# Second FFN head: new interleaving of the Winograd input preparation with the plain steps on ScalarE and VectorE

A Trainium2 kernel in raw Bass, reviewed for correctness before it was run.

## The reference

~~~python
import jax, jax.numpy as jnp
from jax import lax
import numpy as np
D_MODEL = 1024
BATCH = 1
SEQ = 512
DEPTH = 1
HEAD_DIM = 64
N_HEADS_SB = 8
N_HEADS_FOX = 8
D_SB = N_HEADS_SB * HEAD_DIM
D_FOX = N_HEADS_FOX * HEAD_DIM
D_MIX = D_SB + D_FOX
D_IN = 3 * D_SB + 3 * D_FOX + N_HEADS_FOX
D_FF = 2816
D_PLE = 256
BLOCK_Q = 128
EPS = 1e-6
FFN_RES_WEIGHT = 0.5
FORGET_BIAS_INIT = 3.0
kernel_name = "hybrid_stickbreak_fox_macaron_block"
def rms_norm(x, g):
    xf = x.astype(jnp.float32)
    y = xf * lax.rsqrt(jnp.mean(xf * xf, axis=-1, keepdims=True) + EPS)
    return (y * g.astype(jnp.float32)).astype(x.dtype)
def swiglu(h, w_gate, w_up, w_down):
    return (jax.nn.silu(h @ w_gate) * (h @ w_up)) @ w_down
def split_heads(t, n_heads):
    b, s, _ = t.shape
    return t.reshape(b, s, n_heads, HEAD_DIM).transpose(0, 2, 1, 3)
def merge_heads(t):
    b, h, s, d = t.shape
    return t.transpose(0, 2, 1, 3).reshape(b, s, h * d)
def stick_breaking_block(q_blk, k_pre, v_pre, q_start):
    n_q = q_blk.shape[2]
    n_k = k_pre.shape[2]
    z = jnp.einsum('bhqd,bhkd->bhqk', q_blk.astype(jnp.float32), k_pre.astype(jnp.float32)) * (HEAD_DIM ** -0.5)
    t_idx = q_start + jnp.arange(n_q)[:, None]
    s_idx = jnp.arange(n_k)[None, :]
    causal = s_idx < t_idx
    log_1m_beta = jnp.where(causal, jax.nn.log_sigmoid(-z), 0.0)
    tail = lax.cumsum(log_1m_beta, axis=3, reverse=True) - log_1m_beta
    a = jnp.where(causal, jnp.exp(jax.nn.log_sigmoid(z) + tail), 0.0)
    return jnp.einsum('bhqk,bhkd->bhqd', a, v_pre.astype(jnp.float32))
def forgetting_block(q_blk, k_pre, v_pre, fcum_q, fcum_k, q_start):
    n_q = q_blk.shape[2]
    n_k = k_pre.shape[2]
    logits = jnp.einsum('bhqd,bhkd->bhqk', q_blk.astype(jnp.float32), k_pre.astype(jnp.float32)) * (HEAD_DIM ** -0.5)
    logits = logits + fcum_q[..., :, None] - fcum_k[..., None, :]
    t_idx = q_start + jnp.arange(n_q)[:, None]
    s_idx = jnp.arange(n_k)[None, :]
    logits = jnp.where(s_idx <= t_idx, logits, -jnp.inf)
    w = jax.nn.softmax(logits, axis=-1)
    return jnp.einsum('bhqk,bhkd->bhqd', w, v_pre.astype(jnp.float32))
def token_mixer(h, w_in, b_forget, sb_group_g, fox_group_g, w_out):
    b, s, _ = h.shape
    proj = h @ w_in
    o = np.cumsum([0, D_SB, D_SB, D_SB, D_FOX, D_FOX, D_FOX, N_HEADS_FOX])
    q_sb = split_heads(proj[..., o[0]:o[1]], N_HEADS_SB)
    k_sb = split_heads(proj[..., o[1]:o[2]], N_HEADS_SB)
    v_sb = split_heads(proj[..., o[2]:o[3]], N_HEADS_SB)
    q_fx = split_heads(proj[..., o[3]:o[4]], N_HEADS_FOX)
    k_fx = split_heads(proj[..., o[4]:o[5]], N_HEADS_FOX)
    v_fx = split_heads(proj[..., o[5]:o[6]], N_HEADS_FOX)
    f_logit = proj[..., o[6]:o[7]].astype(jnp.float32) + b_forget.astype(jnp.float32)
    fcum = lax.cumsum(jax.nn.log_sigmoid(f_logit), axis=1).transpose(0, 2, 1)
    outs_sb, outs_fx = [], []
    for i in range(s // BLOCK_Q):
        s0 = i * BLOCK_Q
        s1 = s0 + BLOCK_Q
        outs_sb.append(stick_breaking_block(q_sb[:, :, s0:s1], k_sb[:, :, :s1], v_sb[:, :, :s1], s0))
        outs_fx.append(forgetting_block(q_fx[:, :, s0:s1], k_fx[:, :, :s1], v_fx[:, :, :s1],
                                        fcum[:, :, s0:s1], fcum[:, :, :s1], s0))
    o_sb = merge_heads(jnp.concatenate(outs_sb, axis=2))
    o_fx = merge_heads(jnp.concatenate(outs_fx, axis=2))
    merged = jnp.concatenate([rms_norm(o_sb, sb_group_g), rms_norm(o_fx, fox_group_g)], axis=-1)
    return merged.astype(h.dtype) @ w_out
def setup_inputs(seed: int = 0) -> dict:
    key = jax.random.key(seed)
    ks = iter(jax.random.split(key, 32))
    def dense(shape, fan_in):
        return jax.random.normal(next(ks), (DEPTH,) + shape, jnp.float32) * (fan_in ** -0.5)
    def gain(dim):
        return 1.0 + 0.02 * jax.random.normal(next(ks), (DEPTH, dim), jnp.float32)
    inp = {}
    inp["x"] = jax.random.normal(next(ks), (BATCH, SEQ, D_MODEL), jnp.float32)
    inp["p"] = jax.random.normal(next(ks), (DEPTH, BATCH, SEQ, D_PLE), jnp.float32)
    inp["ffn1_pre_g"] = gain(D_MODEL)
    inp["ffn1_w_gate"] = dense((D_MODEL, D_FF), D_MODEL)
    inp["ffn1_w_up"] = dense((D_MODEL, D_FF), D_MODEL)
    inp["ffn1_w_down"] = dense((D_FF, D_MODEL), D_FF)
    inp["ffn1_post_g"] = gain(D_MODEL)
    inp["mix_pre_g"] = gain(D_MODEL)
    inp["w_in"] = dense((D_MODEL, D_IN), D_MODEL)
    inp["b_forget"] = FORGET_BIAS_INIT + 0.5 * jax.random.normal(next(ks), (DEPTH, N_HEADS_FOX), jnp.float32)
    inp["sb_group_g"] = gain(D_SB)
    inp["fox_group_g"] = gain(D_FOX)
    inp["w_out"] = dense((D_MIX, D_MODEL), D_MIX)
    inp["mix_post_g"] = gain(D_MODEL)
    inp["ffn2_pre_g"] = gain(D_MODEL)
    inp["ffn2_w_gate"] = dense((D_MODEL, D_FF), D_MODEL)
    inp["ffn2_w_up"] = dense((D_MODEL, D_FF), D_MODEL)
    inp["ffn2_w_down"] = dense((D_FF, D_MODEL), D_FF)
    inp["ffn2_post_g"] = gain(D_MODEL)
    inp["ple_pre_g"] = gain(D_MODEL)
    inp["w_ple_gate"] = dense((D_MODEL, D_MODEL), D_MODEL)
    inp["w_ple_proj"] = dense((D_PLE, D_MODEL), D_PLE)
    inp["ple_post_g"] = gain(D_MODEL)
    return inp
def reference(x, p, ffn1_pre_g, ffn1_w_gate, ffn1_w_up, ffn1_w_down, ffn1_post_g,
              mix_pre_g, w_in, b_forget, sb_group_g, fox_group_g, w_out, mix_post_g,
              ffn2_pre_g, ffn2_w_gate, ffn2_w_up, ffn2_w_down, ffn2_post_g,
              ple_pre_g, w_ple_gate, w_ple_proj, ple_post_g):
    for i in range(DEPTH):
        f1 = swiglu(rms_norm(x, ffn1_pre_g[i]), ffn1_w_gate[i], ffn1_w_up[i], ffn1_w_down[i])
        x = x + FFN_RES_WEIGHT * rms_norm(f1, ffn1_post_g[i])
        m = token_mixer(rms_norm(x, mix_pre_g[i]), w_in[i], b_forget[i],
                        sb_group_g[i], fox_group_g[i], w_out[i])
        x = x + rms_norm(m, mix_post_g[i])
        f2 = swiglu(rms_norm(x, ffn2_pre_g[i]), ffn2_w_gate[i], ffn2_w_up[i], ffn2_w_down[i])
        x = x + FFN_RES_WEIGHT * rms_norm(f2, ffn2_post_g[i])
        gate = jax.nn.sigmoid(rms_norm(x, ple_pre_g[i]) @ w_ple_gate[i])
        e = gate * (p[i] @ w_ple_proj[i])
        x = x + rms_norm(e, ple_post_g[i])
    return x
_drawn_inputs = setup_inputs
def setup_inputs(seed=0):
    import zlib
    import numpy as np
    out = dict(_drawn_inputs(seed))
    spreads = {}
    factors = {'ffn1_pre_g': 3.938,
     'ffn1_post_g': 5.565,
     'mix_pre_g': 3.333,
     'sb_group_g': 23.919,
     'fox_group_g': 24.442,
     'mix_post_g': 12.32,
     'ffn2_pre_g': 24.019,
     'ffn2_post_g': 37.685,
     'ple_pre_g': 33.9,
     'ple_post_g': 24.111}
    for name, (base, spread) in spreads.items():
        noise = np.random.default_rng([zlib.crc32(name.encode()), seed]).standard_normal(out[name].shape)
        drawn = base * np.exp(spread * noise) if base else spread * noise
        out[name] = __import__('jax').numpy.asarray(drawn.astype(out[name].dtype))
    for name, factor in factors.items():
        out[name] = (out[name] * factor).astype(out[name].dtype)
    return out
~~~

## The kernel before

This version passed the check below.

Parts that the change does not touch are left out, as marked.

~~~python
import concourse.bass as bass
from concourse import mybir
from contextlib import ExitStack
P = 128
SEQ = 512
D = 1024
DC = D // P
FF = 2816
FC = FF // P
HEADS = 8
HD = 64
TILES = HEADS // 2
D_PLE = 256
TB = SEQ // P
EPS = 1e-6
MASKED = -1e30
GAINS = [("ffn1_pre_g", 8), ("ffn1_post_g", 8), ("mix_pre_g", 8), ("sb_group_g", 4), ("fox_group_g", 4),
         ("mix_post_g", 8), ("ffn2_pre_g", 8), ("ffn2_post_g", 8), ("ple_pre_g", 8)]
GAIN_AT = {}
GAIN_ROWS = 0
for _name, _rows in GAINS:
    GAIN_AT[_name] = GAIN_ROWS
    GAIN_ROWS += _rows
SLOTS = 4
STEP_UNITS = 8
STEPS = FC // 2
PLAIN = 3
UP_UNITS = PLAIN * STEP_UNITS
FAST = STEPS - PLAIN
BLOCKS = 7
DOWN_UNITS = 2 * FC
TILE_UNITS = 12
PARTS = DC
PAIR_UNITS = 3
OUT_UNITS = PARTS + PAIR_UNITS * (DC // 2)
EARLY = 6
TAIL_STEPS = 2
BODY_STEPS = STEPS - TAIL_STEPS
TAIL_UNITS = 4 * TAIL_STEPS
PLE_UNITS = 20
U_UP = [0, UP_UNITS + DOWN_UNITS + TILES * TILE_UNITS + OUT_UNITS]
U_DOWN = [u + UP_UNITS for u in U_UP]
U_MIX = U_DOWN[0] + DOWN_UNITS
U_OUT = U_MIX + TILES * TILE_UNITS
U_PAIR = U_OUT + PARTS
PAIR_ORDER = [(0, 0), (1, 0), (0, 1), (0, 2), (1, 1), (1, 2), (2, 0), (2, 1), (2, 2), (3, 0), (3, 1), (3, 2)]
UNITS = U_DOWN[1] + DOWN_UNITS
K_G1, K_T1, K_T2, K_T3, K_G2, K_T4, K_U2 = range(BLOCKS)
SUM_T1, SUM_T3, SUM_T2, SUM_T4 = range(1, 5)
BLOCK_SUM = {K_T1: SUM_T1, K_T2: SUM_T2, K_T3: SUM_T3, K_T4: SUM_T4}
RAW_G1, RAW_U1, RAW_U2, RAW_G2 = range(4)
BLOCK_RAW = [RAW_G1, RAW_G1, RAW_G1, RAW_U1, RAW_G2, RAW_G1, RAW_U2]
BLOCK_BANK = [0, 1, 3, 2, 0, 2, 1]
RING = [0, 1, 2, 3, 4, 5, 1, 2, 0, 3, 4, 1, 2, 5]
RING_FREE = [18, 20, 22, 24, 22, 24]
X_SUM = [4, 9, 11, 10, 8, 8, 12]
X_PARTS = 8 + 4 + BLOCKS
# ... lines 58 to 62 left out
ALIAS_ROW = 28
HID_ROWS = [(36, 38), (18, 42)]
def ple_low_row(i):
    return i + (20 if i < 16 else 24)
MIX_PAIRS = [(3, 4), (2, 5), (0, 1)]
MIX_FIRST = [(2, 0), (2, 1), (2, 2), (3, 0), (3, 1), (3, 2), (0, 2), (0, 1), (1, 2), (0, 0), (1, 0), (1, 1)]
MIX_BANK = [0, 1, 7, 4, 6, 5]
Z_AT = {0: (0, 0, 512), 3: (1, 0, 128), 1: (1, 128, 384), 2: (2, 0, 256)}
Z_BANKS = [[0], [3, 1], [2]]
Z_W = [512, 512, 256]
Z_COLS = sum(Z_W)
PART_BANKS = [[(4,), (7, 4), (4,)], [(7,), (4, 0), (1,)]]
PART_AT = [[(0,), (1, 2), (3,)], [(4,), (5, 6), (7,)]]
PART_ROW = [2, 3, 4, 5, 6, 7, 0, 1]
EVICTED = PARTS - 2
T_PART = [2, 5]
BANK4_FREE = {2: 1, 3: 3, 5: 4}
L_AT = {3: (0, 0, 512), 2: (1, 0, 384), 0: (1, 384, 128), 1: (2, 0, 256)}
PROJ_BANK = [5, 6, 7, 4] * 2
GATE_BANK = [5, 6, 7, 4] * 2
XT_BANK = [1, 2, 3, 0] * 2
LAST_COLS = [slice(0, 256), slice(256, 512)]
LAST_BANK = 5
HALVES = [slice(0, 256), slice(256, 512)]
X_PIECES = [(0, 1), (1, 2), (2, 4), (4, 6), (6, 8)]
X_PIECE = [i for i, (first, end) in enumerate(X_PIECES) for _ in range(first, end)]
N_FFN1_PRE, N_FFN1_POST, N_MIX_PRE, N_SB, N_FOX, N_MIX_POST, N_FFN2_PRE, N_FFN2_POST, N_PLE_PRE = range(9)
SQ_AT = [0, 8, 17, 25, 29, 33, 42, 50, 59, 67]
ADD_AT = [0, 7, 12, 19, 23, 27, 32, 39, 44, 51]
SUM_AT = [0, 1, 3, 4, 5, 6, 8, 9, 11, 12]
HALVED = [N_FFN1_POST, N_FFN2_POST]
ORDER = [range(8), [4, 5, 6, 7, 0, 1, 2, 3], range(8), range(8)]
FIRST_THREE = [(0, 0), (0, 1), (1, 0)]
SECOND_AHEAD = [(), (), (0,), (1, 2), (3,), (4,), (5, 6), (7,)]
# ... lines 97 to 102 left out
def build(nc, t, out):
    f32, f32r = mybir.dt.float32, mybir.dt.float32r
    ALU, ACT, AX = mybir.AluOpType, mybir.ActivationFunctionType, mybir.AxisListType.X
    MUL, ADD, SUB, MAX, MIN = ALU.mult, ALU.add, ALU.subtract, ALU.max, ALU.min
    def ds(start, size):
        return bass.ds(start, size)
    with ExitStack() as ctx:
        def sb(name, shape, dt=f32):
            return ctx.enter_context(nc.sbuf_tensor(name, shape, dt))
        def sem(name):
            return ctx.enter_context(nc.semaphore(name))
# ... lines 114 to 150 left out
        TOK = [slice(0, 2 * P), slice(2 * P, SEQ)]
# ... lines 152 to 195 left out
        bank = [ctx.enter_context(nc.psum_tensor(f"bank{i}", [P, SEQ], f32)) for i in range(8)]
        Z, O_BANK, G_BANK, L_BANKS, T_BANK = bank[0:3], bank[3], bank[4], [bank[5], bank[6]], bank[7]
        LAST_Y = [bank[7], bank[2]]
        PT_BANKS = [L_BANKS[1], L_BANKS[0], T_BANK]
# ... lines 200 to 425 left out
            pool.wait_ge(zeroed, n[0])
            def select(m, sign, op, fill, base=0):
                return pool.affine_select(out=m, in_=m, compare_op=op, fill=fill, base=base,
                                          pattern=[[-sign, m.shape[-1]]], channel_multiplier=sign)
            select(ident[:, :], 1, ALU.not_equal, 1.0).then_inc(consts, 1)
            select(const_in[:, 0, :], 1, ALU.not_equal, 1.0).then_inc(consts, 1)
            select(const_in[:, 1, :], 1, ALU.is_ge, 0.0).then_inc(consts, 1)
            for i in range(2):
                select(const_in[:, 3 + i, :], -1, ALU.is_gt, MASKED).then_inc(consts, 1)
                select(const_in[:, 5 + i, :], 1, ALU.is_ge, MASKED).then_inc(consts, 1)
            pool.wait_ge(w_used, U_DOWN[0] + 4 * (BODY_STEPS - 1))
            pool.memset(plain(f4[:, :]), 0.0).then_inc(f4_zero, 1)
            pool.wait_ge(f4_zero, 1)
            done = 0
            for hh in range(2):
                first = HD * (1 - hh)
                low, high = (slice(first + 32 * i, first + 32 * i + 32) for i in range(2))
                for block, value in ((k_low[hh][others[hh], :], 0.0), (q_aug[hh][low, :], 0.0), (k_aug[hh][low, :], 1.0),
                                     (q_aug[hh][high, :], 1.0), (k_aug[hh][high, :], 0.0)):
                    if done:
                        pool.wait_ge(pad_zero, done)
                    pool.memset(plain(block), value).then_inc(pad_zero, 1)
                    done += 1
            pool.wait_ge(pad_zero, 10)
            pool.memset(plain(wf_r), 0.0).then_inc(wf_zero, 1)
        CONSTS, IDENT = 10, 4
        def gate_bank(r, c):
            return bank[LAST_BANK if c.start else GATE_BANK[r]]
        def w_slot(p, slot, first, size=P):
            return w_r[:, p, slot, first:first + size]
        def v_source(kind):
            return (T_BANK, O_BANK)[kind][:, :].rearrange("p (s h d) -> p s h d", s=TB, h=2)
        @block.scalar
        def _(act):
            def split_hi(u, slot, after=None):
                if after is not None:
                    act.wait_ge(w_used, after)
                if isinstance(u, int):
                    act.wait_ge(raw_loaded[slot], 16 * (u // SLOTS + 1))
                    if U_MIX <= u < U_MIX + TILE_UNITS:
                        act.wait_ge(raw_loaded_2nd[slot], 16 * ((u - U_MIX) // SLOTS + 1))
                else:
                    act.wait_ge(raw_loaded[slot], u)
                act.activation(w_slot(0, slot, 0, 4 * P), w_raw[:, slot, :], ACT.Copy).then_inc(w_hi, 1)
            def ahead(base, i, stride, j):
                slot = (base + j) % SLOTS
                if isinstance(i, int):
                    u = base + stride * i + j
                    if u + SLOTS < UNITS:
                        split_hi(u + SLOTS, u % SLOTS, after=u + 1)
                else:
                    split_hi(16 * ((base + j) // SLOTS + 2) + i * (4 * stride), slot, after=base + j + 1 + stride * i)
            def squares(n, k, src, c=slice(0, SEQ)):
                if k >= 2:
                    act.wait_ge(added, ADD_AT[n] + max(1, k - 2))
                act.activation(sq[:, k % 2, c], src, ACT.Square).then_inc(squared, 1)
            def factor(n, slot, s_bank, count, half=0, c=slice(0, SEQ)):
                act.wait_ge(summed, SUM_AT[n] + half + 1)
                act.activation(rms[:, slot, c], s_bank[:, c], ACT.Ln, bias=eps_col[:, :], scale=1.0 / count).then_inc(ln_done, 1)
                act.wait_ge(ln_done, SUM_AT[n] + half + 1)
                act.activation(rms[:, slot, c], rms[:, slot, c], ACT.Exp, scale=-0.5).then_inc(rms_ready, 1)
            def factor_halves(n, banks):
                for h, c in enumerate(HALVES):
                    factor(n, 0, banks[h], D, h, c)
            def prep(stage, n, gain, used, between=None):
                g = GAIN_AT[gain]
                if used:
                    act.wait_ge(w_used, used)
                for i, k in enumerate(ORDER[stage]):
                    for h, c in enumerate(HALVES if i == 0 else (slice(0, SEQ),)):
                        act.wait_ge(x_ready, updated(stage, 0) - 1 + h if i == 0 else updated(stage, i))
                        act.activation(xg[:, 0, k, c], xT[:, k, c], ACT.Copy, scale=gains[:, g + k:g + k + 1]).then_inc(xg_hi, 1)
                    squares(n, i, xT[:, k, :])
                    if between:
                        between(i)
            def block_split_hi(f, q, k):
                n = BLOCKS * q + k
                before = ring_before(n)
                place = RING[n % len(RING)]
                if before is None:
                    act.wait_ge(w_used, U_UP[f] + RING_FREE[place])
                else:
                    act.wait_ge(block_used, BLOCKS * FAST * f + before + 1)
                if k in BLOCK_SUM:
                    act.wait_ge(block_sum, 4 * (FAST * f + q) + BLOCK_SUM[k])
                else:
                    act.wait_ge(block_loaded[q % 2][BLOCK_RAW[k]], 16 * (FAST // 2 * f + q // 2 + 1))
                act.activation(ring[0][place], raw_set[q % 2][BLOCK_RAW[k]], ACT.Copy).then_inc(block_hi, 1)
            def x_hi(f, j):
                act.wait_ge(x_sum, 12 * f + X_SUM[j])
                act.activation(xc[0][j], x_src[j], ACT.Copy).then_inc(xc_hi, 1)
            def hid_split_hi(f, s, slot):
                act.activation(hid[slot][0], hidden_f[:, ds(2 * s, 2), :], ACT.Copy).then_inc(hid_hi, 1)
            def up(f, pre_bank):
                n = N_FFN1_PRE if f == 0 else N_FFN2_PRE
                def split(u):
                    split_hi(U_UP[f] + u, u % SLOTS, after=U_UP[f] + u - SLOTS + 1)
                def hidden(s):
                    for a in range(2):
                        act.wait_ge(gate_out, 2 * (PLAIN * f + s) + a + 1)
                        act.activation(plain_tmp[a], plain_tmp[a], ACT.Silu).then_inc(silu_done, 1)
                if f == 0:
                    split(10)
                    factor(n, 0, pre_bank, D)
                    split(11)
                    hidden(0)
                    for u in range(12, 20):
                        split(u)
                        for j in {13: (0,), 16: (1,), 17: (2, 3), 18: (4, 5), 19: (6,)}.get(u, ()):
                            x_hi(f, j)
                    hidden(1)
                    split(20)
                    split(21)
                else:
                    split(12)
                    factor(n, 0, pre_bank, D)
                    split(13)
                    split(14)
                    x_hi(f, 0)
                    split(15)
                    hidden(0)
                    for u in range(16, 20):
                        split(u)
                        for j in {17: (1,), 18: (2, 3), 19: (4, 5)}.get(u, ()):
                            x_hi(f, j)
                    hidden(1)
                    split(20)
                    x_hi(f, 6)
                    split(21)
                block_split_hi(f, 0, K_G1)
                split(22)
                split(23)
                block_split_hi(f, 0, K_T1)
                block_split_hi(f, 0, K_T2)
                for q in range(FAST):
                    par, at = q % 2, FAST * f + q
                    last = q == FAST - 1
                    used = BLOCKS * at
                    block_split_hi(f, q, K_T3)
                    if q == 0:
                        hidden(2)
                    else:
                        act.wait_ge(gate2_done, at)
                        act.activation(sil[1 - par][:, 1, :], sil[1 - par][:, 1, :], ACT.Silu).then_inc(silu2_done, 1)
                    block_split_hi(f, q, K_G2)
                    act.wait_ge(block_used, used + K_G1 + 1)
                    if q >= 2:
                        act.wait_ge(fast_h, at - 1)
                    elif q == 1:
                        act.wait_ge(h_f, 2 * PLAIN * (f + 1))
                    act.activation(sil[par][:, 0, :], bank[4 * (1 - par)][:, :], ACT.Copy).then_inc(g1_copied, 1)
                    block_split_hi(f, q, K_T4)
                    block_split_hi(f, q, K_U2)
                    if not last:
                        block_split_hi(f, q + 1, K_G1)
                        block_split_hi(f, q + 1, K_T1)
                    else:
                        act.wait_ge(block_lo, BLOCKS * (FAST * f + FAST - 1))
                        act.wait_ge(h_f, 2 * PLAIN * f + 2)
                        hid_split_hi(f, 0, 0)
                        for i in range(2):
                            act.wait_ge(block_used, used + K_T3 + 1)
                            split_hi(U_DOWN[f] + i, i)
                    act.wait_ge(u_done, at + 1)
                    act.wait_ge(block_used, used + K_G2 + 1)
                    act.activation(sil[par][:, 0, :], bank[4 * (1 - par)][:, :], ACT.Silu).then_inc(silu1_done, 1)
                    if not last:
                        block_split_hi(f, q + 1, K_T2)
                act.wait_ge(gate2_done, FAST * (f + 1))
                act.activation(sil[1][:, 1, :], sil[1][:, 1, :], ACT.Silu).then_inc(silu2_done, 1)
                act.wait_ge(block_used, BLOCKS * FAST * (f + 1))
                for i in range(2, 4):
                    split_hi(U_DOWN[f] + i, i)
            def e_copy(r):
                act.wait_ge(e_done, r + 1)
                half, b = divmod(r, TB)
                act.activation(e_tok[TB * half + b], bank[PROJ_BANK[r]][:, :], ACT.Copy).then_inc(e_copied, 1)
            def split_ple(i, slot, used):
                act.wait_ge(w_used, used)
                act.wait_ge(ple_loaded[slot], 8 * (i - slot) + 16)
                act.activation(ple_row(0, i), ple_raw[slot].unsqueeze(1), ACT.Copy).then_inc(ple_hi, 1)
            def down(f):
                n = N_FFN1_POST if f == 0 else N_FFN2_POST
                base = U_DOWN[f] + 4 * BODY_STEPS
                act.preload_act_table_set("natural_log_exp_and_others")
                def step(s, slot):
                    act.wait_ge(w_used, U_DOWN[f] + 4 * s)
                    hid_split_hi(f, s + 1, slot)
                    if f == 1:
                        for i in range(2):
                            split_ple(2 * s - 2 + i, i, U_DOWN[f] + 4 * s)
                    for j in range(4):
                        ahead(U_DOWN[f], s, 4, j)
                act.wait_ge(fast_h, FAST * (f + 1))
                hid_split_hi(f, 1, 1)
                for j in range(4):
                    ahead(U_DOWN[f], 0, 4, j)
                with act.Fori(0, BODY_STEPS // 2) as s2:
                    step(2 * s2 + 1, 0)
                    step(2 * s2 + 2, 1)
                act.wait_ge(w_used, base)
                hid_split_hi(f, STEPS - 1, 0)
                if f == 1:
                    for i in range(2):
                        split_ple(2 * BODY_STEPS - 2 + i, i, base)
                    act.wait_ge(p_loaded, 16)
                    for c in range(2):
                        act.activation(pT_r[0][:, c, :], pT[:, c, :], ACT.Copy).then_inc(p_hi, 1)
                for j in range(4):
                    ahead(base, 0, 4, j)
                for m in range(4):
                    if m == 3:
                        act.wait_ge(w_used, base + 4)
                    else:
                        act.wait_ge(y_done, 6 * f + m + 1)
                    squares(n, m, bank[m + 4][:, :])
                for j in range(4, 7):
                    ahead(base, 0, 4, j)
                if f == 1:
                    for i in range(2):
                        split_ple(PLE_UNITS - 2 + i, i, base + 6)
                for m in range(4, 8):
                    if m == 7:
                        act.wait_ge(w_used, base + 8)
                        for h, c in enumerate(HALVES):
                            squares(n, 7, bank[3][:, c], c)
                    else:
                        act.wait_ge(y_done, 6 * f + m)
                        squares(n, m, bank[m - 4][:, :])
                ahead(base, 0, 4, 7)
                if f == 1:
                    act.wait_ge(w_lo, UNITS)
                    e_copy(0)
                factor_halves(n, (bank[4], bank[7]))
            def qk_split(tile, kind):
                first = isinstance(tile, int) and tile == 0
                act.wait_ge(hold_ready, (2, 4)[kind] if first else 6 * tile + 3 * kind)
                q, k, cq = ((q_both, k_twice, 0), (qf_both, kf_twice, 3))[kind]
                for hh in range(2):
                    act.activation(q[hh][halves[hh], :], hold[halves[hh], cq, :], ACT.Copy).then_inc(qk_hi, 1)
                    act.activation(k[hh][halves[hh], :], hold[halves[hh], cq + 1, :], ACT.Copy).then_inc(qk_hi, 1)
            def v_split(tile, kind):
                act.wait_ge(v_t, 2 * tile + kind + 1)
                act.activation(v_r[kind][:, :, :, 0, :], v_source(kind), ACT.Copy).then_inc(v_hi, 1)
            def softplus(hd):
                for b in range(3):
                    e = el[:, 512 * b:512 * b + Z_W[b]]
                    act.wait_ge(z_done, 3 * hd + b + 1)
# ... lines 674 to 909 left out
        def _(dve):
# ... lines 911 to 944 left out
                    dve.wait_ge(xg_hi, 9 * stage + h if i == 0 else x_at(stage, i))
                    dve.scalar_tensor_tensor(xg[:, 1, k, c], xT[:, k, c], gains[:, g + k:g + k + 1],
                                             plain(xg[:, 0, k, c]), MUL, SUB).then_inc(xg_lo, 1)
            def into_x(stage, n, gain, source, pre_gain, between=None):
                g = GAIN_AT[gain]
                def update(i, at, c=slice(0, SEQ)):
                    m = ORDER[stage][i]
                    tmp = gu[2 + i % 2][:, c]
                    dve.scalar_tensor_tensor(tmp, source(m)[:, c], gains[:, g + m:g + m + 1], rms[:, 0, c], MUL, MUL)\
                       .then_inc(y_scaled, 1)
                    if i > 1:
                        low(stage, i - 1, pre_gain)
                    dve.wait_ge(y_scaled, at)
                    if stage == 1 and c.start == 0:
                        dve.wait_ge(x_loaded[X_PIECE[m]], 16)
                    dve.tensor_tensor(xT[:, m, c], xT[:, m, c], tmp, ADD).then_inc(x_ready, 1)
                for h, c in enumerate(HALVES):
                    dve.wait_ge(rms_ready, SUM_AT[n] + h + 1)
                    update(0, 9 * (stage - 1) + h + 1, c)
                low(stage, 0, pre_gain)
                for i in range(1, DC):
                    update(i, 9 * (stage - 1) + i + 2)
                    add(n + 1, i - 1)
                    if between:
                        between(i - 1)
                low(stage, DC - 1, pre_gain)
                add(n + 1, DC - 1)
                if between:
                    between(DC - 1)
            def early(base, stride):
                def between(k):
                    if k >= 2:
                        ahead(base, 0, stride, k - 2)
                return between
            def block_split_lo(f, q, k):
                n = BLOCKS * q + k
                place = RING[n % len(RING)]
                dve.wait_ge(block_hi, BLOCKS * FAST * f + n + 1)
                dve.tensor_tensor(ring[1][place], raw_set[q % 2][BLOCK_RAW[k]], plain(ring[0][place]), SUB).then_inc(block_lo, 1)
            def add_block(f, q, into, other, loaded):
                raw = raw_set[q % 2]
                dve.wait_ge(block_loaded[q % 2][loaded], 16 * (FAST // 2 * f + q // 2 + 1))
                dve.tensor_tensor(raw[into], raw[into], raw[other], ADD).then_inc(block_sum, 1)
            def make_t1(f, q):
                dve.wait_ge(block_lo, BLOCKS * (FAST * f + q) + K_G1 + 1)
                add_block(f, q, RAW_G1, RAW_U1, RAW_U1)
            def make_t3(f, q):
                dve.wait_ge(block_sum, 4 * (FAST * f + q) + SUM_T1)
                add_block(f, q, RAW_U1, RAW_U2, RAW_U2)
            def make_t2(f, q):
                dve.wait_ge(block_lo, BLOCKS * (FAST * f + q) + K_T1 + 1)
                add_block(f, q, RAW_G1, RAW_U2, RAW_U2)
            def make_t4(f, q):
                dve.wait_ge(block_lo, BLOCKS * (FAST * f + q) + K_G2 + 1)
                add_block(f, q, RAW_G1, RAW_G2, RAW_G2)
            def x_part(f, i):
                at = 12 * f
                if i < DC:
                    g = GAIN_AT[("ffn1_pre_g", "ffn2_pre_g")[f]]
                    dve.scalar_tensor_tensor(xn[:, i, :], xT[:, i, :], gains[:, g + i:g + i + 1], rms[:, 0, :],
                                             MUL, MUL).then_inc(x_sum, 1)
                elif i == DC:
                    dve.wait_ge(x_sum, at + DC)
                    dve.tensor_tensor(xs[K_T1], xn[:, 4:8, TOK[1]], xn[:, 0:4, TOK[1]], SUB).then_inc(x_sum, 1)
                elif i == DC + 1:
                    dve.tensor_tensor(xs[K_T3], xn[:, 0:4, TOK[0]], xn[:, 0:4, TOK[1]], SUB).then_inc(x_sum, 1)
                elif i == DC + 2:
                    dve.wait_ge(x_sum, at + DC + 1)
                    dve.tensor_tensor(xs[K_T2], xs[K_T1], xn[:, 0:4, TOK[0]], ADD).then_inc(x_sum, 1)
                elif i == DC + 3:
                    dve.wait_ge(x_sum, at + DC + 3)
                    dve.tensor_tensor(xs[K_U2], xs[K_T2], xn[:, 4:8, TOK[0]], SUB).then_inc(x_sum, 1)
                else:
                    j = i - DC - 4
                    dve.wait_ge(xc_hi, BLOCKS * f + j + 1)
                    dve.tensor_tensor(xc[1][j], x_src[j], plain(xc[0][j]), SUB).then_inc(xc_lo, 1)
            def hid_split_lo(f, s, slot):
                dve.wait_ge(hid_hi, STEPS * f + 1 + s)
                dve.tensor_tensor(hid[slot][1], hidden_f[:, ds(2 * s, 2), :], plain(hid[slot][0]), SUB).then_inc(hid_lo, 1)
            def up(f):
                n = N_FFN1_PRE if f == 0 else N_FFN2_PRE
                def split(u):
                    lo_of(U_UP[f] + u + 1, u % SLOTS)
                def plain_out(s):
                    banks = bank[4 * (s % 2):4 * (s % 2) + 4]
                    done = U_UP[f] + STEP_UNITS + STEP_UNITS * s
                    if s == 0 and f == 1:
                        done += 4
                    dve.wait_ge(w_used, done)
                    for a in range(2):
                        dve.tensor_tensor(plain_tmp[a], banks[a][:, :], rms[:, 0, :], MUL).then_inc(gate_out, 1)
                    for a in range(2):
                        dve.scalar_tensor_tensor(plain_tmp[2 + a], banks[2 + a][:, :], -1.0, rms[:, 0, :], MUL, MUL)\
                           .then_inc(up_out, 1)
                    for a in range(2):
                        at = 2 * (PLAIN * f + s) + a + 1
                        dve.wait_ge(silu_done, at)
                        dve.wait_ge(up_out, at)
                        dve.tensor_tensor(hidden_f[:, 2 * s + a, :], plain_tmp[a], plain_tmp[2 + a], MUL).then_inc(h_f, 1)
                if f == 0:
                    split(10)
                    split(11)
                    dve.wait_ge(rms_ready, SUM_AT[n] + 1)
                    dve.wait_ge(const_hi, 1)
                    x_part(f, 0)
                    x_part(f, 1)
                    plain_out(0)
                    for u in range(12, 20):
                        split(u)
                        for i in range(2):
                            x_part(f, 2 * (u - 11) + i)
                    plain_out(1)
                    split(20)
                    x_part(f, 18)
                    split(21)
                else:
                    for u in range(12, 16):
                        split(u)
                        if u == 12:
                            dve.wait_ge(rms_ready, SUM_AT[n] + 1)
                        for i in range(2):
                            x_part(f, 2 * (u - 12) + i)
                    plain_out(0)
                    for u in range(16, 20):
                        split(u)
                        for i in range(2):
                            x_part(f, 2 * (u - 12) + i)
                    plain_out(1)
                    split(20)
                    x_part(f, 16)
                    x_part(f, 17)
                    split(21)
                    x_part(f, 18)
                block_split_lo(f, 0, K_G1)
                make_t1(f, 0)
                split(22)
                make_t3(f, 0)
                split(23)
                block_split_lo(f, 0, K_T1)
                make_t2(f, 0)
                block_split_lo(f, 0, K_T2)
                def tokens(ap):
                    return ap.rearrange("p t (a n) -> p t a n", a=2)
                def up1(q):
                    at, banks = FAST * f + q, bank[4 * (1 - q % 2):4 * (1 - q % 2) + 4]
                    dve.wait_ge(block_used, BLOCKS * at + K_U2 + 1)
                    dve.wait_ge(gate2_done, at + 1)
                    u = nup[q % 2][:, 0, :]
                    dve.tensor_tensor(u, banks[1][:, :], u, ADD).then_inc(up1_done, 1)
                def fast_hidden(q):
                    at = FAST * f + q
                    dve.wait_ge(silu1_done, at + 1)
                    dve.wait_ge(silu2_done, at + 1)
                    dve.wait_ge(up1_done, at + 1)
                    s = PLAIN + q
                    out = hidden_f[:, 2 * s:2 * s + 2, :].rearrange("p a (t n) -> p t a n", t=2)
                    dve.tensor_tensor(out, tokens(sil[q % 2]), tokens(nup[q % 2]), MUL).then_inc(fast_h, 1)
                for q in range(FAST):
                    at, banks = FAST * f + q, bank[4 * (1 - q % 2):4 * (1 - q % 2) + 4]
                    used = BLOCKS * at
                    last = q == FAST - 1
                    u, up2 = (nup[q % 2][:, i, :] for i in range(2))
                    if q == 0:
                        block_split_lo(f, q, K_T3)
                        plain_out(2)
                    else:
                        up1(q - 1)
                        block_split_lo(f, q, K_T3)
                    block_split_lo(f, q, K_G2)
                    make_t4(f, q)
                    if q:
                        fast_hidden(q - 1)
                    block_split_lo(f, q, K_T4)
                    block_split_lo(f, q, K_U2)
                    dve.wait_ge(block_used, used + K_T2 + 1)
                    dve.wait_ge(g1_copied, at + 1)
                    dve.tensor_tensor(u, sil[q % 2][:, 0, :], banks[3][:, :], SUB).then_inc(u_done, 1)
                    if not last:
                        block_split_lo(f, q + 1, K_G1)
                    else:
                        hid_split_lo(f, 0, 0)
                    dve.wait_ge(block_used, used + K_T3 + 1)
                    dve.wait_ge(u_done, at + 1)
                    dve.tensor_tensor(up2, banks[2][:, :], u, ADD).then_inc(t_done, 1)
                    dve.wait_ge(t_done, at + 1)
                    dve.tensor_tensor(up2, banks[1][:, :], up2, ADD).then_inc(up2_done, 1)
                    if not last:
                        make_t1(f, q + 1)
                        make_t3(f, q + 1)
                        block_split_lo(f, q + 1, K_T1)
                        make_t2(f, q + 1)
                    else:
                        for i in range(2):
                            lo_of(U_DOWN[f] + i + 1, i)
                    dve.wait_ge(block_used, used + K_T4 + 1)
                    dve.tensor_tensor(sil[q % 2][:, 1, :], banks[2][:, :], u, ADD).then_inc(gate2_done, 1)
                    if not last:
                        block_split_lo(f, q + 1, K_T2)
                up1(FAST - 1)
                fast_hidden(FAST - 1)
                for i in range(2, 4):
                    lo_of(U_DOWN[f] + i + 1, i)
            def ple_lo_row(i, slot):
                dve.wait_ge(ple_hi, i + 1)
                dve.tensor_tensor(ple_row(1, i), ple_raw[slot].unsqueeze(1), plain(ple_row(0, i)), SUB).then_inc(ple_lo, 1)
            def down(f):
                n = N_FFN1_POST if f == 0 else N_FFN2_POST
                base = U_DOWN[f] + 4 * BODY_STEPS
                def step(s, slot):
                    hid_split_lo(f, s + 1, slot)
                    if f == 1:
                        for i in range(2):
                            ple_lo_row(2 * s - 2 + i, i)
                    for j in range(4):
                        ahead(U_DOWN[f], s, 4, j)
                hid_split_lo(f, 1, 1)
                for j in range(4):
                    ahead(U_DOWN[f], 0, 4, j)
                with dve.Fori(0, BODY_STEPS // 2) as s2:
                    step(2 * s2 + 1, 0)
                    step(2 * s2 + 2, 1)
                hid_split_lo(f, STEPS - 1, 0)
                if f == 1:
                    for i in range(2):
                        ple_lo_row(2 * BODY_STEPS - 2 + i, i)
                    for c in range(2):
                        dve.wait_ge(p_hi, c + 1)
                        dve.tensor_tensor(pT_r[1][:, c, :], pT[:, c, :], plain(pT_r[0][:, c, :]), SUB).then_inc(p_lo, 1)
                for j in range(4):
                    ahead(base, 0, 4, j)
                for m in range(4):
                    add(n, m)
                    if m == 0:
                        dve.wait_ge(squared, SQ_AT[n] + 1)
                    dve.tensor_copy(y_low[:, m, :], bank[m + 4][:, :]).then_inc(y_copied, 1)
                for j in range(4, 7):
                    ahead(base, 0, 4, j)
                if f == 1:
                    for i in range(2):
                        ple_lo_row(PLE_UNITS - 2 + i, i)
                for m in range(4, 6):
                    add(n, m)
                add_last_two(n)
                ahead(base, 0, 4, 7)
            def hold_tile_column(c, src, held=hold_ready):
                scale = HD ** -0.5 if c in (0, 3) else 1.0
                dve.scalar_tensor_tensor(hold[:, c, :], src, scale, rms[:, 0, :], MUL, MUL).then_inc(held, 1)
            def qk_split(tile, kind):
                q, k, low, cq = ((q_both, k_twice, k_low, 0), (qf_both, kf_twice, k_aug, 3))[kind]
                for hh in range(2):
# ... lines 1195 to 1491 left out
        def _(pe):
# ... lines 1493 to 1961 left out
            for r in range(4, 8):
                pe.wait_ge(sig_done, r - 3)
                for c in LAST_COLS if r == 2 * TB - 1 else (slice(0, SEQ),):
                    if c.start:
                        pe.wait_ge(sig_done, 5)
                    for k in range(DC):
                        gate(r, k, c)
                for x in {5: (4, 5), 7: (6, 7)}.get(r, ()):
                    pe.wait_ge(out_ready, x - 3)
                    x_transpose(x)
NAMES = ["ffn1_w_gate", "ffn1_w_up", "ffn1_w_down", "w_in", "b_forget", "w_out", "ffn2_w_gate", "ffn2_w_up", "ffn2_w_down",
         "w_ple_gate", "w_ple_proj", "ple_post_g"]
def kernel(**inputs):
# ... lines 1975 to 1983 left out
    for name, array in laid_out.items():
        arrays[f"in_{name}"] = np.ascontiguousarray(array)
        tensors[name] = nc.dram_tensor(f"in_{name}", arrays[f"in_{name}"].shape, mybir.dt.float32, kind="ExternalInput").ap()
    out = nc.dram_tensor("out_x", (1, SEQ, D), mybir.dt.float32, kind="ExternalOutput").ap()
# ... lines 1988 to 1991 left out
~~~

## The change

The change starts the activation side of the seven-product fast path sooner in the second FFN. VectorE now builds all eight normalised chunks and the four sums and differences during weight units 12 to 15, before it evacuates the first plain step. ScalarE follows with the high-part copies one or two units earlier, so the low-part subtractions can be spread over units 16 to 21. The set of operations, their per-semaphore order and the arithmetic are meant to stay the same.

~~~diff
--- before.py
+++ after.py
@@ -542,16 +542,16 @@
                     split(13)
                     split(14)
                     x_hi(f, 0)
                     split(15)
+                    x_hi(f, 1)
                     hidden(0)
                     for u in range(16, 20):
                         split(u)
-                        for j in {17: (1,), 18: (2, 3), 19: (4, 5)}.get(u, ()):
+                        for j in {16: (2,), 17: (3,), 18: (4, 5), 19: (6,)}.get(u, ()):
                             x_hi(f, j)
                     hidden(1)
                     split(20)
-                    x_hi(f, 6)
                     split(21)
                 block_split_hi(f, 0, K_G1)
                 split(22)
                 split(23)
@@ -1061,18 +1061,22 @@
                     for u in range(12, 16):
                         split(u)
                         if u == 12:
                             dve.wait_ge(rms_ready, SUM_AT[n] + 1)
-                        for i in range(2):
-                            x_part(f, 2 * (u - 12) + i)
+                        for i in range(3):
+                            x_part(f, 3 * (u - 12) + i)
                     plain_out(0)
-                    for u in range(16, 20):
-                        split(u)
-                        for i in range(2):
-                            x_part(f, 2 * (u - 12) + i)
+                    split(16)
+                    x_part(f, 12)
+                    split(17)
+                    x_part(f, 13)
+                    x_part(f, 14)
+                    split(18)
+                    x_part(f, 15)
+                    split(19)
+                    x_part(f, 16)
                     plain_out(1)
                     split(20)
-                    x_part(f, 16)
                     x_part(f, 17)
                     split(21)
                     x_part(f, 18)
                 block_split_lo(f, 0, K_G1)
~~~

## The check

The check is the build for the chip, then a run in the instruction-level simulator with its race detector on. The run must end, and the outputs must be finite and agree with the reference within bounds. The ways it can end:

A. it passes
B. a data race: two accesses to the same memory (SBUF, PSUM or DRAM) that nothing orders, a PSUM bank conflict among them
C. a semaphore race: a wait that different increments can meet, or an increment or clear that is not ordered with a wait and can change what the wait sees
D. deadlock or hang: instructions wait on each other for ever, whether the build finds the cycle, the simulator stops, or the run times out
E. NaN or inf turns up in an output or on the way
F. wrong values: finite, but they differ from the reference by more than the check allows
G. a read of memory that was never written or still holds another tile's data, or an access out of bounds
H. the build refuses the kernel: no space, an operand or instruction that the hardware rules do not allow, or a check of the builder such as low-precision accumulation
I. the chip stops the program with an error

## The review, before the run

Only the `f == 1` branches of the two `up` functions change, so the risks are lost or doubled pieces, a ScalarE/VectorE wait cycle, and a write that moved ahead of a wait protecting its memory.

**Coverage and counts.**
- `x_part(f, 3 * (u - 12) + i)` over u = 12..15 gives parts 0–11. Then come 12; 13, 14; 15; 16; 17; 18. All 19 parts appear once, in order.
- ScalarE issues `x_hi` 0 after split 14, 1 after 15, 2 after 16, 3 after 17, 4 and 5 after 18, and 6 after 19. That is seven, in order.
- `x_sum`, `xc_hi` and `xc_lo` therefore keep their meaning at every count. `w_hi`, `w_lo`, `gate_out`, `silu_done` and `h_f` also keep their own order.

**ScalarE waits** (`12 * f + X_SUM[j]`, with f = 1).
- `x_hi(0)` needs 16, met by part 3 in VectorE's u = 13 group.
- `x_hi(1)` needs 21, met by part 8 after VectorE's split 14. ScalarE issued its own split 14 earlier, so there is no cycle.
- `x_hi(2)`, `x_hi(3)` and `x_hi(6)` need 23, 22 and 24, met by parts 10, 9 and 11. All three now precede `plain_out(0)`. `x_hi(4)` and `x_hi(5)` need 20.

**VectorE waits** (`BLOCKS * f + j + 1`).
- Part 12 needs `x_hi(0)`, long done. Parts 13 and 14 follow split 17 and need `x_hi(1)` and `x_hi(2)`. ScalarE issues both before its split 17.
- Part 15 follows split 18 and needs `x_hi(3)`. Part 16 follows split 19 and needs `x_hi(4)`. Part 17 needs `x_hi(5)` and part 18 needs `x_hi(6)`, both ahead of ScalarE's split 20.

**Silu handshake.** `hidden(0)` on ScalarE is now behind `x_hi(1)`, which needs part 8. VectorE reaches part 8 before it blocks on `silu_done` in `plain_out(0)`. `hidden(1)` is behind `x_hi(6)`, which needs part 11, also earlier. Neither can lock.

**Plain step 0.** `plain_out(0)` waits for `w_used` at `U_UP + 12`. VectorE has finished split 15 by then, so the low parts of the first twelve units exist. `plain_out(1)` still follows split 19.

**VectorE read after write.** The Trainium skill's "VectorE: DVE Perf Modes" says the pipeline drain does not make a dependent read safe without a semaphore. Parts 8, 10 and 11 keep their `x_sum` waits (`at + DC`, `at + DC + 1`, `at + DC + 3`). Part 9 relies on part 8's wait for all of `xn`.

**Memory reused early.** This is the least certain place, because the allocation lines are not shown. Parts 8–11 formerly ran behind `plain_out(0)`'s `w_used` wait.
- `split(14)` and `split(15)` wait for `w_hi`, which ScalarE raises only after `w_used` reaches `U_UP + 11` and `U_UP + 12`. Parts 9–11 therefore keep the old bound, and part 8 loses one unit.
- Those units read `xg` and `w_r`. `RING_FREE` values 18 to 24 fit ring places laid over `xg` and `w_r`, which stay live through unit 24. `xn` and `xs` cannot be there in the version that passed.
- Mixer reads precede the normaliser: VectorE's `rms_ready` wait follows ScalarE's `summed` wait on PE.

**Overlap of `xs` with `plain_tmp`.** If they shared bytes, `plain_out(0)` would now overwrite fresh sums.
- `xs[K_U2]` cannot share them, since its low part is read after `plain_out(1)` in the passing code.
- For T1, T2 and T3 the visible order does not exclude it. The wait on `h_f` before the q = 1 write of `sil[1]` suggests that `plain_tmp` lies in the `sil`/`nup` rows.
- `hidden_f` rows 6–21 are 16 rows not written until `fast_hidden`, exactly the size of `xn` plus `xs`. That is the likelier home.

**Destinations `xc`.** They are live through the fast loop beside `sil` and `nup`, so the earlier `x_hi(1)` and `x_hi(6)` cannot hit `plain_tmp`. The first FFN already runs `x_hi(6)` and part 16 before its second plain evacuation.

**Numerics, shapes, PSUM.** Every operand is unchanged. `rms` is still awaited at u = 12. The evacuated banks are the same and no new reader appears.

Chances: A 0.80, B 0.08, C 0.01, D 0.04, E 0.01, F 0.04, G 0.01, H 0.01, I 0.00.

Forecast: A.

## The result

The version failed with a data race.

~~~text
RaceCondition: Single-core race (core 0)
WRITE(over_49) without proper synchronization with prior op READ(over_49) which is DVE instruction #785, but this WRITE is only synchronized with DVE instructions through #784.
Prior Instruction I-4132 : DVE TensorTensor wait:S[up_out]>=7 out=[dt.float32@scratch_set:[[11264, 128], [1, 512]]] in=[dt.float32@over_49_set+6144:[[8192, 128], [1, 512]], dt.float32@over_49_set+7168:[[8192, 128], [1, 512]]] op=AluOpType.mult  update:S[h_full]++1
Current Instruction I-4155 : DVE TensorTensor wait:S[w_used]>=152 out=[dt.float32@over_49_set+6144:[[8192, 128], [1, 512]]] in=[dt.float32@bank4_set:[[512, 128], [1, 512]], dt.float32@rms_set:[[1024, 128], [1, 512]]] op=AluOpType.mult  update:S[gate_out]++1
~~~

## The repair

A later version passed the same check. Against the failing version:

~~~diff
--- before.py
+++ after.py
@@ -1025,18 +1025,20 @@
                 n = N_FFN1_PRE if f == 0 else N_FFN2_PRE
                 def split(u):
                     lo_of(U_UP[f] + u + 1, u % SLOTS)
                 def plain_out(s):
                     banks = bank[4 * (s % 2):4 * (s % 2) + 4]
                     done = U_UP[f] + STEP_UNITS + STEP_UNITS * s
                     if s == 0 and f == 1:
                         done += 4
                     dve.wait_ge(w_used, done)
+                    if s:
+                        dve.wait_ge(h_f, 2 * (PLAIN * f + s))
                     for a in range(2):
                         dve.tensor_tensor(plain_tmp[a], banks[a][:, :], rms[:, 0, :], MUL).then_inc(gate_out, 1)
                     for a in range(2):
                         dve.scalar_tensor_tensor(plain_tmp[2 + a], banks[2 + a][:, :], -1.0, rms[:, 0, :], MUL, MUL)\
                            .then_inc(up_out, 1)
                     for a in range(2):
                         at = 2 * (PLAIN * f + s) + a + 1
                         dve.wait_ge(silu_done, at)
                         dve.wait_ge(up_out, at)
~~~

## Why

**The two accesses.** The prior instruction waits for `S[up_out]>=7`. In `plain_out` that value is `2 * (PLAIN * f + s) + a + 1`, and 2·(3·1 + 0) + 0 + 1 = 7. So it is the first multiply of plain step 0 in the second FFN, which reads `plain_tmp[0]` and `plain_tmp[2]`.

The current instruction waits for `S[w_used]>=152`. `U_UP[1]` is 24 + 44 + 48 + 20 = 136, and 136 + 8 + 8·1 = 152. So it is the first gate evacuation of plain step 1, and it overwrites `plain_tmp[0]`. Both name `over_49_set+6144`. This is a write after a read, both on VectorE.

**Why nothing orders them.** In the failing version `plain_out` takes no wait on `h_f`. What the detector credits VectorE with having proved about its own work comes here from the waits it executes. The last such wait in plain step 0 is the second multiply's `dve.wait_ge(up_out, at)`, with 8. It covers the second up evacuation, the data operation just ahead of the first multiply. That fits "through #784", with #785 the multiply.

**How the old order covered it.** Parts 8 to 11 lay between the two plain steps.
- Part 10 waits for `x_sum` ≥ `at + DC + 1` = 12 + 9 = 21, which is part 8's increment. Part 8 was issued after the multiplies, so this wait proved them finished.
- Part 11's wait on part 10 did the same again.
- Parts 13 and 14 did it through `x_hi(1)` and `x_hi(2)`, which wait for `x_sum` 21 and 23.

**What the change removed.** `x_part(f, 3 * (u - 12) + i)` puts parts 0 to 11 ahead of `plain_out(0)`. Between the plain steps there remain splits 16 to 19 and parts 12 to 16. Those parts wait for `xc_hi`, which rests on `x_sum` values of at most 24, all reached before the multiplies. `w_used` ≥ 152 means units up to 15 are used, and VectorE's split 15 also precedes them. The self-wait that had protected `plain_tmp` by accident was gone.

The ScalarE hunk is not the cause. Its `x_hi` calls wait for the same `x_sum` values in either place. That combination was not run separately.

**The repair.** `if s: dve.wait_ge(h_f, 2 * (PLAIN * f + s))` is the whole of it. For f = 1, s = 1 it waits for 8: six increments from the first FFN and two from plain step 0. Both multiplies have then completed, so all four `plain_tmp` buffers are free. It cures the missing order rather than hiding it. It cannot lock, since the increments come earlier on the same engine.

For s = 1 with f = 0, parts 8 to 11 already lie between the steps. For s = 2, `make_t1` waits for VectorE's own later `block_lo`. There the new wait is redundant by the code.

**Not settled.** The tool message names one race. By the same argument the writes to `plain_tmp[1]` to `[3]` were unordered too, but no run shows it. The bodies of `lo_of` and the TensorE waits are left out; the tool message confirms that none of them closed the gap.

## On a chip

Harm on a chip looks unlikely: the read and the overwrite run on one in-order engine, with about ten VectorE operations between them (the second multiply, four splits, five parts). The Trainium skill's "VectorE: DVE Perf Modes" reports that one intervening VectorE operation removed the stale reads it measured. It measured read after write and not this write after read, so that is an inference, and no chip run is shown.

## The review in hindsight

The review followed the moved parts' own operands. It weighed `plain_tmp`, the buffer of the code they moved across, as memory that the sums might overlap, but did not follow its reads and writes from one plain step to the next. The step that stopped short is "Parts 8, 10 and 11 keep their `x_sum` waits". It is true for the reads inside those parts. The review took the waits to have no other duty, and did not ask what else they ordered from their old place between `plain_out(0)` and `plain_out(1)`.

Next to it, "`plain_out(1)` still follows split 19" settled plain step 1 by program order and by the weight units. The review cited the skill page on same-engine hazards, yet applied it only to reads after writes.

The visible code was enough to suspect the fault, though the body of `lo_of` is not shown. `plain_out(s)` writes `plain_tmp[a]` after a wait on `w_used` alone, and the previous call's multiplies read those same buffers and increment only `h_f`. Listing the VectorE waits left between the two calls gives `xc_hi` values resting on `x_sum` ≤ 24, all issued before the multiplies, together with the waits inside the splits. Letter B got 0.08. The review's "least certain place" concerned hidden allocations, while the fault needed none of them.

## What to carry to other kernels

When instructions move past a block that reuses scratch buffers, list the waits that used to stand between two passes of that block and ask what each proved about the engine's own earlier instructions. A wait written for one buffer may be the only thing ordering a write after a read on another. The race detector shown here did not accept VectorE program order for this write after read, so for a scratch buffer rewritten every step, check that each rewrite waits, directly or through another wait, for the completion of every earlier reader, those on its own engine included (for these an explicit drain of that engine serves too).
